# A change to a kernel

A Trainium2 kernel in Tile. Each change is traced through the code before it is run; then its result is given, and at the end why.

## The inputs

From the reference program:

~~~python
D_MODEL = 1024
BATCH = 1
SEQ = 512
DEPTH = 2
EPS = 1e-6
ROPE_THETA = 500000.0
Q_BLOCK = 128
D_FF = 2816
NEG_BIG = -1e30
FORCE_SCORE = 1e9
A_HEADS = 6
A_Q_RANK = 192
A_KV_RANK = 128
A_NOPE = 64
A_ROPE = 32
A_V = 64
B_HEADS = 6
B_KV_GROUPS = 2
B_HPG = B_HEADS // B_KV_GROUPS
B_DH = 64
B_ROT = B_DH // 4
CMP_LEN = 32
CMP_STRIDE = 16
SLC_LEN = 64
SLC_TOPN = 16
WINDOW = 512
C_HEADS = 4
C_DH = 32
C_ROT = C_DH // 4
MIX_WIDTH = A_HEADS * A_V + B_HEADS * B_DH + C_HEADS * 2 * C_DH
A_COLS = A_Q_RANK + A_KV_RANK + A_ROPE
B_COLS = B_HEADS * B_DH + 6 * B_KV_GROUPS * B_DH + 3 * B_HEADS
C_COLS = 3 * C_HEADS * 2 * C_DH
IN_COLS = A_COLS + B_COLS + C_COLS
kernel_name = 'hybrid_mla_nsa_diffattn_macaron'
~~~

The reference program's inputs, by name, type and shape:

~~~text
x: float32 [1, 512, 1024]
positions: int32 [1, 512]
ffn1_norm: float32 [2, 1024]
ffn1_wg: float32 [2, 1024, 2816]
ffn1_wu: float32 [2, 1024, 2816]
ffn1_wd: float32 [2, 2816, 1024]
mix_norm: float32 [2, 1024]
w_in: float32 [2, 1024, 2290]
mla_q_norm: float32 [2, 192]
mla_kv_norm: float32 [2, 128]
mla_w_uq: float32 [2, 192, 576]
mla_w_ukv: float32 [2, 128, 768]
nsa_pe_k: float32 [2, 32, 64]
nsa_pe_v: float32 [2, 32, 64]
nsa_phi_k1: float32 [2, 2048, 64]
nsa_phi_k2: float32 [2, 64, 64]
nsa_phi_v1: float32 [2, 2048, 64]
nsa_phi_v2: float32 [2, 64, 64]
diff_lq1: float32 [2, 32]
diff_lk1: float32 [2, 32]
diff_lq2: float32 [2, 32]
diff_lk2: float32 [2, 32]
diff_sub_norm: float32 [2, 64]
w_out: float32 [2, 1024, 1024]
ffn2_norm: float32 [2, 1024]
ffn2_wg: float32 [2, 1024, 2816]
ffn2_wu: float32 [2, 1024, 2816]
ffn2_wd: float32 [2, 2816, 1024]
final_norm: float32 [1024]
~~~

## The kernel

This version passes the check below. Lines that stand in the diff are not repeated here, as marked.

~~~python
import math
from contextlib import ExitStack
import concourse.bass as bass
import concourse.tile as tile
from concourse import mybir
from concourse._compat import with_exitstack
F32 = mybir.dt.float32
F32R = mybir.dt.float32r
BF16 = mybir.dt.bfloat16
I32 = mybir.dt.int32
AF = mybir.ActivationFunctionType
ALU = mybir.AluOpType
AX = mybir.AxisListType
P = 128
T = 512
NT = T // P
D = 1024
KD = D // P
DFF = 2816
# ... lines 20 to 25 stand in the diff
C_SCALE = 32.0 ** -0.5
INV_A = [float.fromhex(v) for v in (
    "0x1.0000000000000p+0", "0x1.c2ef780000000p-2", "0x1.8d27600000000p-3", "0x1.5dc95a0000000p-4",
    "0x1.3411900000000p-5", "0x1.0f53860000000p-6", "0x1.ddee9e0000000p-8", "0x1.a4ee400000000p-9",
    "0x1.72ba420000000p-10", "0x1.46831a0000000p-11", "0x1.1f91f00000000p-12", "0x1.fa8b860000000p-14",
    "0x1.be21880000000p-15", "0x1.88ec200000000p-16", "0x1.5a0f4e0000000p-17", "0x1.30c94e0000000p-18")]
INV_B = [float.fromhex(v) for v in (
    "0x1.0000000000000p+0", "0x1.8d27600000000p-3", "0x1.3411900000000p-5", "0x1.ddee9e0000000p-8",
    "0x1.72ba420000000p-10", "0x1.1f91f00000000p-12", "0x1.be21880000000p-15", "0x1.5a0f4e0000000p-17")]
INV_C = [float.fromhex(v) for v in (
    "0x1.0000000000000p+0", "0x1.3411900000000p-5", "0x1.72ba420000000p-10", "0x1.be21880000000p-15")]
T_POS = [(0, 0), (1, 0), (2, 0), (1, 384)]
C_ID, C_ONE, C_BLK, C_MSK, C_CM, C_C01, C_FRQ, C_SGN, C_END = 0, 128, 256, 384, 512, 640, 768, 771, 774
@with_exitstack
def tile_hybrid_trunk(ctx: ExitStack, tc: tile.TileContext, I, out, dbg=None):
# ... lines 41 to 47 stand in the diff
    sp = ctx.enter_context(tc.tile_pool(name="sp", bufs=1))
    pp = ctx.enter_context(tc.tile_pool(name="pp", bufs=1, space=bass.MemoryType.PSUM))
    dp = ctx.enter_context(tc.tile_pool(name="dp", bufs=1, space=bass.MemoryType.DRAM))
    uid = [0]
# ... lines 52 to 61 stand in the diff
        return sp.tile(list(shape), dt, tag=tag, name=nm(tag), bufs=bufs)
    def f32(ap):
        return ap.bitcast(F32) if ap.dtype == F32R else ap
    def split(src, hi, lo, scale=None):
        if scale is None:
            sc.copy(hi, src)
            ve.tensor_tensor(lo, src, f32(hi), op=ALU.subtract)
        else:
# ... lines 70 to 76 stand in the diff
        return hl
    def move(dst, src):
        sy.dma_start(f32(dst), f32(src))
    PASS = ((0, 0), (0, 1), (1, 0))
    def mm3(ps, pairs, first=True, last=True):
        n = len(pairs)
        for k, (w, x) in enumerate(pairs):
            for j, (a, b) in enumerate(PASS):
                pe.matmul(ps, w(a), x(b), start=first and k == 0 and j == 0, stop=last and k == n - 1 and j == 2)
    def rsqrt(ps, mul, out_scale=None, extra=None):
        ms = tmp()
        ve.tensor_scalar(ms, ps, mul, EPS, op0=ALU.mult, op1=ALU.add)
        y = tmp()
        sc.activation(y, ms, AF.Ln)
        sc.activation(y, y, AF.Exp, scale=-0.5)
        a = tmp()
        ve.scalar_tensor_tensor(a, y, -0.5, y, op0=ALU.mult, op1=ALU.mult)
        ve.tensor_tensor(a, a, ms, op=ALU.mult)
        r = small([P, T], "rstd", bufs=3)
        ve.scalar_tensor_tensor(r, a, 1.5, y, op0=ALU.add, op1=ALU.mult)
        return r
    cst = cp.tile([P, C_END], F32, name="cst")
    sy.dma_start(cst, I["consts"])
    ident = cst[:, C_ID:C_ID + P]
    ones = cst[:, C_ONE:C_ONE + P]
    blk = cst[:, C_BLK:C_BLK + P]
    cmask = cst[:, C_CM:C_CM + P].rearrange("p (i c) -> p i c", i=NT)
    c01 = cst[:, C_C01:C_C01 + P].rearrange("p (i c) -> p i c", i=NT)
    idb = cp.tile([P, P], BF16, name="idb")
    mskb = cp.tile([P, P], BF16, name="mskb")
    gp.tensor_copy(idb, ident)
# ... lines 108 to 143 stand in the diff
        for k in range(KD):
            t = btile()
            split(x[k], t[:, 0], t[:, 1], gains[:, gi, k:k + 1])
            hl.append(t)
            sq = tmp()
            sc.activation(sq, x[k], AF.Square)
            if acc is None:
                acc = sq
# ... lines 152 to 160 stand in the diff
        hs = []
        for f in range(KF):
# ... lines 163 to 169 stand in the diff
                pss.append(pj)
            if rs is None:
# ... lines 172 to 178 stand in the diff
            ht = btile()
# ... lines 180 to 186 stand in the diff
                mm3(py, [((lambda a, k=k, w=w: w[:, a, k * P:(k + 1) * P]),
                          (lambda b, k=k, c0=c0: hs[c0 + k][:, b])) for k in range(n)],
                    first=c0 == 0, last=c0 + n == KF)
            ve.scalar_tensor_tensor(x[m], py, 0.5, x[m], op0=ALU.mult, op1=ALU.add)
    SWAP16 = [(i + 16) % 32 for i in range(32)]
    SWAP8 = [i + 8 if i < 8 else i - 8 if i < 16 else i for i in range(32)]
    SWAP4 = [i + 4 if i < 4 else i - 4 if i < 8 else i for i in range(32)]
    def rope(dst, src, cos, sin, swap):
        sw = tmp()
        r0, r1 = dst[1]
        ve.stream_shuffle(sw[r0:r1], src, swap)
        ve.tensor_tensor(dst[0][r0:r1], src, cos[r0:r1], op=ALU.mult)
        gp.tensor_tensor(sw[r0:r1], sw[r0:r1], sin[r0:r1], op=ALU.mult)
        gp.tensor_tensor(dst[0][r0:r1], dst[0][r0:r1], sw[r0:r1], op=ALU.add)
    def tables(g, by=None):
        t = btile(F32)
        for j in range(2):
            sy.dma_start(t[:, j], tabs[g, j])
            if by is not None:
                gp.tensor_tensor(t[:, j], t[:, j], by, op=ALU.mult)
        return t[:, 0], t[:, 1]
    def to_natural(vt):
        ps = psum("s")
        for i in range(NT):
            pe.transpose(ps[:, i * P:(i + 1) * P], vt[:, i * P:(i + 1) * P], ident)
        v = btile(shape=(P, NT, 2, P))
        p4 = ps.rearrange("p (i h d) -> p i h d", i=NT, h=2)
        split(p4, v[:, :, :, 0:64], v[:, :, :, 64:128])
        return v
    def scores(passes):
        b, c = btile(F32), tmp()
        pn = [b[:, 0, 0:128], c[:, 0:256], b[:, 0, 128:512], b[:, 1]]
        sm = small([P, NT], "sm", bufs=4)
        for i in range(NT):
            n = (i + 1) * P
            ps = psum("s")
            for j, (q, k) in enumerate(passes):
                pe.matmul(ps[:, :n], q[:, i * P:n], k[:, :n], start=j == 0, stop=False)
            pe.matmul(ps[:, n - P:n], idb, mskb, start=False, stop=True)
            nmx = small([P, 1], "nmx", bufs=8)
            ve.reduce_max(nmx, ps[:, :n], axis=AX.X, negate=True)
# ... lines 228 to 234 stand in the diff
                bb, c = T_POS[j]
                if bb != b:
                    continue
                for i in range(j, NT):
                    o = c + (i - j) * P
                    pe.transpose(banks[b][:, o:o + P], pn[i][:, j * P:(j + 1) * P], ident)
            n = 2 * P if b == 2 else T
            split(banks[b][:, :n], pt[b][:, 0, :n], pt[b][:, 1, :n])
        return pt
    def weigh(po, pt, v, h, first, last):
        for j in reversed(range(NT)):
            b, c = T_POS[j]
            n = T - j * P
            f = first and j == NT - 1
            skip = first
            if f:
                pe.matmul(po[:, j * P:], v[:, j, h], pt[b][:, 0, c:c + n], start=True, stop=False, skip_group_check=skip)
            pe.matmul(po[:64, j * P:], v[:, j, h, 0:64], pt[b][:, 1, c:c + n], start=False, stop=False, skip_group_check=skip)
# ... lines 253 to 390 stand in the diff
            split(pt, ph[:, 0], ph[:, 1])
            xk = []
            xt = wp.tile([P, 2, WPAD], F32R, tag="whl", name=nm("whl"), bufs=3)
            for j in range(2):
                k = xt[:, j].rearrange("p (g n) -> p g n", g=2)
                for g in range(2):
                    move(k[0:64, g, 0:T], hl[64 * g:64 * g + 64, j])
                    move(k[0:64, g, T:], ph[:, j])
                    move(k[64:128, g, 0:T - 8], hl[64 * g:64 * g + 64, j, 8:])
                    move(k[64:128, g, T:T + 24], ph[:, j, 8:])
                xk.append(k.rearrange("p g (n b) -> p g n b", b=16))
            w = weights(phi[l])
            pj = psum("m")
            p3 = pj[:, :68].rearrange("p (g n) -> p g n", g=2)
            mm3(p3, [((lambda a, b=b: w[:, a, b * P:(b + 1) * P]), (lambda a, b=b: xk[a][:, :, :, b])) for b in range(8)])
            y1 = small([64, 2, 34], "y1", bufs=1)
            sc.copy(y1, p3[64:128])
            bias = small([64, 1], "cb")
            ve.tensor_tensor(bias, p3[0:64, 0, 32:33], y1[:, 0, 33:34], op=ALU.add)
            z = small([64, 2, 32], "cz", bufs=1)
            gp.memset(z, 0.0)
            ve.scalar_tensor_tensor(z[:, :, 0:31], p3[0:64, :, 0:31], bias, y1[:, :, 1:32], op0=ALU.add, op1=ALU.add)
            e = small([64, 2, 32], "ce", bufs=1)
            sc.activation(e, z, AF.Exp, scale=-1.0)
            ve.tensor_scalar(e, e, 1.0, None, op0=ALU.add)
            ve.reciprocal(e, e)
            ve.tensor_tensor(z, z, e, op=ALU.mult)
            zh = small([64, 2, 64], "czh", F32R)
            split(z.rearrange("p g c -> p (g c)"), zh[:, 0], zh[:, 1])
            return zh
        zk = compress(8, I["phi_k1"], I["pe_k"])
        zv = compress(9, I["phi_v1"], I["pe_v"])
        p2h = weights(I["phi2"][l], 64, 192)
        pj = psum("m")
        mm3(pj[:, :64], [((lambda a: p2h[:64, a, 0:128]), (lambda b: zk[:, b]))])
        kc = small([P, 2, 2, 32], "kc", F32R, bufs=1)
        split(pj[:, :64].rearrange("p (g c) -> p g c", g=2), kc[:, 0], kc[:, 1])
        pj = psum("m")
        for g in range(2):
            mm3(pj[:32, 64 * g:64 * g + 64], [((lambda a: zv[:, a, 32 * g:32 * g + 32]), (lambda b: p2h[:64, b, 128:192]))])
        vc = small([32, 2, P], "vc", F32R, bufs=1)
        split(pj[:32, :P].rearrange("p (g d) -> p g d", g=2), vc[:, :, 0:64], vc[:, :, 64:128])
        vca = small([P, 6, P], "vca", F32R, bufs=1)
        gp.memset(f32(vca), 0.0)
# ... lines 435 to 452 stand in the diff
            mx = small([P, 2, 6], "cmx")
            ve.reduce_max(mx, t4, axis=AX.X)
            ve.tensor_tensor(t4, t4, mx.unsqueeze(3).broadcast_to([P, 2, 6, 32]), op=ALU.subtract)
            sc.activation(t[:, :384], t[:, :384], AF.Exp)
            ve.reduce_sum(mx, t4, axis=AX.X)
            ve.reciprocal(mx, mx)
            gc = gate[:, i0:i0 + 2, 0:18].rearrange("p i (h b) -> p i h b", b=3)[:, :, :, 0]
            ve.tensor_tensor(mx, mx, gc, op=ALU.mult)
            gp.tensor_tensor(t4, t4, c01[:, i0:i0 + 2].unsqueeze(2).broadcast_to([P, 2, 6, 32]), op=ALU.mult)
            gp.tensor_tensor(t4, t4, mx.unsqueeze(3).broadcast_to([P, 2, 6, 32]), op=ALU.mult)
            for i in range(2):
                o = (i0 + i) * P
                pe.transpose(cb[0][:, o:o + P], t[:, i * 192:i * 192 + P], ident)
# ... lines 466 to 572 stand in the diff
        if dbg == "mix" and l == 0:
            break
        ffn(l, 3 * l + 2, I["ffn2_gu"], I["ffn2_d"])
    if dbg:
        for k in range(KD):
            sy.dma_start(out[:, k], x[k])
        return
    acc = None
    for k in range(KD):
        sq = tmp()
        sc.activation(sq, x[k], AF.Square)
        if acc is not None:
            gp.tensor_tensor(sq, sq, acc, op=ALU.add)
        acc = sq
    ps = psum("m")
    pe.matmul(ps, ones, acc, start=True, stop=True)
    rs = rsqrt(ps, 1.0 / D)
    for k in range(KD):
        o = tmp()
        ve.scalar_tensor_tensor(o, x[k], gains[:, 3 * L, k:k + 1], rs, op0=ALU.mult, op1=ALU.mult)
        sy.dma_start(out[:, k], o)
def _consts():
    import numpy as np
    c = np.zeros((P, C_END), np.float32)
    i = np.arange(P)
    c[:, C_ID:C_ID + P] = np.eye(P)
    c[:, C_ONE:C_ONE + P] = 1.0
    c[:, C_BLK:C_BLK + P] = (i[:, None] // 64 == i[None, :] // 64)
    c[:, C_MSK:C_MSK + P] = np.where(i[None, :] > i[:, None], -1e30, 0.0)
    for t in range(NT):
        q = t * P + i[:, None]
        j = np.arange(32)[None, :]
        ok = (16 * j + 31 <= q) & (j < 31)
        c[:, C_CM + 32 * t:C_CM + 32 * t + 32] = np.where(ok, 0.0, -1e30)
        c[:, C_C01 + 32 * t:C_C01 + 32 * t + 32] = ok
    for g, (inv, per) in enumerate(((INV_A, 32), (INV_B, 64), (INV_C, 32))):
        n = len(inv)
        for p in range(P):
            r = p % per
            if r < 2 * n:
                c[p, C_FRQ + g] = inv[r % n]
                c[p, C_SGN + g] = -1.0 if r < n else 1.0
    return c
def _lay(inputs):
    import numpy as np
    v = {k: np.asarray(a) for k, a in inputs.items()}
    o = {"consts": _consts()}
    o["xT"] = v["x"][0].T.reshape(KD, P, T).transpose(1, 0, 2)
    o["positions"] = v["positions"]
    g = [v[n][l] for l in range(L) for n in ("ffn1_norm", "mix_norm", "ffn2_norm")] + [v["final_norm"]]
    o["gains"] = np.stack(g).reshape(3 * L + 1, KD, P).transpose(2, 0, 1)
    for f in ("ffn1", "ffn2"):
        w = np.stack([v[f + "_wg"], v[f + "_wu"]], 1)
        o[f + "_gu"] = w.reshape(L, 2, KD, P, KF, P).transpose(0, 4, 1, 3, 2, 5).reshape(L, KF, 2, P, KD * P)
        o[f + "_d"] = v[f + "_wd"].reshape(L, KF, P, KD, P).transpose(0, 3, 2, 1, 4).reshape(L, KD, P, KF * P)
    B, C = 352, 352 + 1170
    cols = list(range(0, 128)) + list(range(128, 192)) + list(range(320, 352))
# ... lines 630 to 636 stand in the diff
    w = np.concatenate([wi[:, :, cols], wi[:, :, gates], pad, wi[:, :, rest]], 2)
    o["w_in"] = w.reshape(L, KD, P, 18, P).transpose(0, 3, 2, 1, 4).reshape(L, 18, P, KD * P)
    zero = np.zeros((L, 64), np.float32)
    o["mla_g"] = np.stack([v["mla_q_norm"][:, :P], np.concatenate([v["mla_q_norm"][:, P:], zero], 1), v["mla_kv_norm"]], 2)
    uq = v["mla_w_uq"].reshape(L, 192, 6, 96)
    o["w_uq"] = np.concatenate([uq[..., :64].reshape(L, 192, 384), uq[..., 64:].reshape(L, 192, 192)], 2)
    kvw = v["mla_w_ukv"].reshape(L, P, 6, 2, 64)
    o["w_ukv"] = kvw.transpose(0, 1, 3, 2, 4).reshape(L, P, 768)
    for n in "kv":
        ph = v[f"nsa_phi_{n}1"].reshape(L, 2, 2, 8, 64, 64)
        o[f"phi_{n}1"] = ph.transpose(0, 2, 4, 3, 1, 5).reshape(L, P, 8 * P)
        o[f"pe_{n}"] = v[f"nsa_pe_{n}"].transpose(0, 2, 1)
# ... lines 649 to 655 stand in the diff
def kernel(**inputs):
    import numpy as _np
    import concourse.bacc as _bacc
    import concourse.tile as _tile
    from concourse import mybir as _mybir
    from concourse.bass_utils import run_bass_kernel_spmd as _run
    nc = _bacc.Bacc("TRN2", target_bir_lowering=False, num_devices=1)
    arrays, args = {}, {}
    for name, a in _lay(inputs).items():
        arrays[f"in_{name}_dram"] = a
        args[name] = nc.dram_tensor(f"in_{name}_dram", a.shape, _mybir.dt.from_np(a.dtype), kind="ExternalInput").ap()
    out = nc.dram_tensor("out_0_dram", (P, KD, T), F32, kind="ExternalOutput").ap()
    with _tile.TileContext(nc) as tc:
        tile_hybrid_trunk(tc, args, out)
    r = _run(nc, [arrays], core_ids=[0])
    got = r.results[0]["out_0_dram"]
    return _np.ascontiguousarray(got.transpose(1, 0, 2).reshape(D, T).T[None])
~~~

## The check

Each version is built for the chip and then run in the instruction-level simulator with its race detector on. The run must end, and the outputs must be finite and agree with the reference within bounds. A version can fail by a data race, a semaphore race, a deadlock, NaN or inf, wrong values, a read of memory that it has not written, or a refusal by the build. The simulator fills memory that was never written with NaN and refuses most reads of bytes that still belong to an earlier tile. Tile gives a tile its slot at its first write; tiles of one tag take their slots in the order in which the code first writes them, while other ready work may be reordered; a deadlock over slots is found when the kernel is built.

## Change 1, to the kernel above

~~~diff
--- before.py
+++ after.py
@@ -20,6 +20,7 @@
 KF = DFF // P
 L = 2
 EPS = 1e-6
+NB = 35
 WPAD = 2 * (T + 32)
 A_SCALE = 96.0 ** -0.5
 B_SCALE = 64.0 ** -0.5
@@ -41,7 +42,6 @@
     nc = tc.nc
     pe, ve, sc, gp, sy = nc.tensor, nc.vector, nc.scalar, nc.gpsimd, nc.sync
     cp = ctx.enter_context(tc.tile_pool(name="cp", bufs=1))
-    xp = ctx.enter_context(tc.tile_pool(name="xp", bufs=1))
     wp = ctx.enter_context(tc.tile_pool(name="wp", bufs=1))
     bp = ctx.enter_context(tc.tile_pool(name="bp", bufs=1))
     tp = ctx.enter_context(tc.tile_pool(name="tp", bufs=1))
@@ -52,10 +52,15 @@
     def nm(s):
         uid[0] += 1
         return f"{s}_{uid[0]}"
-    def psum(tag, shape=(P, T)):
-        return pp.tile(list(shape), F32, tag=tag, name=nm("ps" + tag), bufs={"m": 3, "s": 3, "o": 2}[tag])
+    BANKS = {"m": 2, "s": 3, "t": 2, "o": 1}
+    ALL = "mstmstso"
+    turn = [0]
+    def psum(tags, shape=(P, T)):
+        turn[0] += 1
+        tag = tags[turn[0] % len(tags)]
+        return pp.tile(list(shape), F32, tag=tag, name=nm("ps" + tag), bufs=BANKS[tag])
     def btile(dt=F32R, shape=(P, 2, T)):
-        return bp.tile(list(shape), dt, tag="b", name=nm("b"), bufs=30)
+        return bp.tile(list(shape), dt, tag="b", name=nm("b"), bufs=NB)
     def tmp(dt=F32, shape=(P, T)):
         return tp.tile(list(shape), dt, tag="t", name=nm("t"), bufs=7)
     def small(shape, tag, dt=F32, bufs=2):
@@ -70,7 +75,7 @@
             sc.mul(hi, src, scale)
             ve.scalar_tensor_tensor(lo, src, scale, f32(hi), op0=ALU.mult, op1=ALU.subtract)
     def weights(src, rows=P, cols=8 * P):
-        raw = wp.tile([P, 8 * P], F32, tag="raw", name=nm("raw"), bufs=3)
+        raw = wp.tile([P, 8 * P], F32, tag="raw", name=nm("raw"), bufs=2)
         sy.dma_start(raw[:rows, :cols], src)
         hl = wp.tile([P, 2, WPAD], F32R, tag="whl", name=nm("whl"), bufs=3)
         split(raw[:rows, :cols], hl[:rows, 0, :cols], hl[:rows, 1, :cols])
@@ -108,36 +113,41 @@
     gp.tensor_copy(mskb, cst[:, C_MSK:C_MSK + P])
     gains = cp.tile([P, 3 * L + 1, KD], F32, name="gains")
     sy.dma_start(gains, I["gains"])
-    x = []
-    for k in range(KD):
-        t = xp.tile([P, T], F32, name=f"x{k}")
-        sy.dma_start(t, I["xT"][:, k])
-        x.append(t)
-    pos_i = tmp(I32)
-    sy.dma_start(pos_i, I["positions"].broadcast_to([P, T]))
-    pos = tmp()
-    ve.tensor_copy(pos, pos_i)
+    x = [None] * KD
+    xs = dp.tile([P, KD, T], F32, name="xs")
+    def load_x(src):
+        for k in range(0, KD, 2):
+            t = btile(F32)
+            for j in range(2):
+                sy.dma_start(t[:, j], src[:, k + j])
+                x[k + j] = t[:, j]
+    load_x(I["xT"])
     tabs = dp.tile([3, 2, P, T], F32, name="tabs")
-    for g in range(3):
-        ang, n, r = tmp(), tmp(), tmp()
-        ve.tensor_scalar(ang, pos, cst[:, C_FRQ + g:C_FRQ + g + 1], None, op0=ALU.mult)
-        ve.tensor_scalar(n, ang, 1.0 / (2 * math.pi), 12582912.0, op0=ALU.mult, op1=ALU.add)
-        ve.tensor_scalar(n, n, -12582912.0, None, op0=ALU.add)
-        c1 = 6.28125
-        c2 = float.fromhex("0x1.fb4p-10")
-        c3 = 2 * math.pi - c1 - c2
-        ve.scalar_tensor_tensor(r, n, -c1, ang, op0=ALU.mult, op1=ALU.add)
-        ve.scalar_tensor_tensor(r, n, -c2, r, op0=ALU.mult, op1=ALU.add)
-        ve.scalar_tensor_tensor(r, n, -c3, r, op0=ALU.mult, op1=ALU.add)
-        ve.tensor_scalar(r, r, 3.1415925, -3.1415925, op0=ALU.min, op1=ALU.max)
-        s, h = tmp(), tmp()
-        sc.activation(s, r, AF.Sin)
-        sc.activation(h, r, AF.Sin, scale=0.5)
-        ve.tensor_scalar(s, s, cst[:, C_SGN + g:C_SGN + g + 1], None, op0=ALU.mult)
-        ve.tensor_tensor(h, h, h, op=ALU.mult)
-        ve.tensor_scalar(h, h, -2.0, 1.0, op0=ALU.mult, op1=ALU.add)
-        sy.dma_start(tabs[g, 0], h)
-        sy.dma_start(tabs[g, 1], s)
+    def rotary():
+        pos_i = tmp(I32)
+        sy.dma_start(pos_i, I["positions"].broadcast_to([P, T]))
+        pos = tmp()
+        ve.tensor_copy(pos, pos_i)
+        for g in range(3):
+            ang, n, r = tmp(), tmp(), tmp()
+            ve.tensor_scalar(ang, pos, cst[:, C_FRQ + g:C_FRQ + g + 1], None, op0=ALU.mult)
+            ve.tensor_scalar(n, ang, 1.0 / (2 * math.pi), 12582912.0, op0=ALU.mult, op1=ALU.add)
+            ve.tensor_scalar(n, n, -12582912.0, None, op0=ALU.add)
+            c1 = 6.28125
+            c2 = float.fromhex("0x1.fb4p-10")
+            c3 = 2 * math.pi - c1 - c2
+            ve.scalar_tensor_tensor(r, n, -c1, ang, op0=ALU.mult, op1=ALU.add)
+            ve.scalar_tensor_tensor(r, n, -c2, r, op0=ALU.mult, op1=ALU.add)
+            ve.scalar_tensor_tensor(r, n, -c3, r, op0=ALU.mult, op1=ALU.add)
+            ve.tensor_scalar(r, r, 3.1415925, -3.1415925, op0=ALU.min, op1=ALU.max)
+            s, h = tmp(), tmp()
+            sc.activation(s, r, AF.Sin)
+            sc.activation(h, r, AF.Sin, scale=0.5)
+            ve.tensor_scalar(s, s, cst[:, C_SGN + g:C_SGN + g + 1], None, op0=ALU.mult)
+            ve.tensor_tensor(h, h, h, op=ALU.mult)
+            ve.tensor_scalar(h, h, -2.0, 1.0, op0=ALU.mult, op1=ALU.add)
+            sy.dma_start(tabs[g, 0], h)
+            sy.dma_start(tabs[g, 1], s)
     def norm_in(gi):
         hl = []
         acc = None
@@ -152,9 +162,10 @@
             else:
                 gp.tensor_tensor(sq, sq, acc, op=ALU.add)
                 acc = sq
-        ps = psum("m")
+        ps = psum("o")
         pe.matmul(ps, ones, acc, start=True, stop=True)
         return hl, ps
+    last_silu = [None]
     def ffn(l, gi, wgu, wd):
         xg, ps = norm_in(gi)
         rs = None
@@ -163,7 +174,7 @@
             w2 = [weights(wgu[l, f, j]) for j in range(2)]
             pss = []
             for j in range(2):
-                pj = psum("m")
+                pj = psum(ALL)
                 wj = w2[j]
                 mm3(pj, [((lambda a, k=k, wj=wj: wj[:, a, k * P:(k + 1) * P]),
                           (lambda b, k=k: xg[k][:, b])) for k in range(KD)])
@@ -172,7 +183,7 @@
                 rs = rsqrt(ps, 1.0 / D)
             g = tmp()
             ve.tensor_tensor(g, pss[0], rs, op=ALU.mult)
-            sc.activation(g, g, AF.Silu)
+            last_silu[0] = sc.activation(g, g, AF.Silu)
             u = tmp()
             ve.tensor_tensor(u, pss[1], rs, op=ALU.mult)
             gp.tensor_tensor(u, u, g, op=ALU.mult)
@@ -180,7 +191,7 @@
             split(u, ht[:, 0], ht[:, 1])
             hs.append(ht)
         for m in range(KD):
-            py = psum("m")
+            py = psum(ALL)
             for c0 in range(0, KF, 8):
                 n = min(8, KF - c0)
                 w = weights(wd[l, m, :, c0 * P:(c0 + n) * P], cols=n * P)
@@ -228,7 +239,7 @@
             sc.activation(pn[i], ps[:, :n], AF.Exp, bias=nmx, accum_out=sm[:, i:i + 1])
         return pn, sm
     def turned(pn):
-        banks = [psum("s") for _ in range(3)]
+        banks = [psum("t") for _ in range(3)]
         pt = [btile(), btile(), tmp(F32R, (P, 2, 2 * P))]
         for b in range(3):
             for j in range(NT):
@@ -253,138 +264,136 @@
             if not f:
                 pe.matmul(po[:, j * P:], v[:, j, h], pt[b][:, 0, c:c + n], start=False, stop=last and j == 0, skip_group_check=skip)
     def fold(po, dst, s):
-        t = tmp()
-        sc.copy(t[64 * s:64 * s + 64], po[64:128])
-        ve.tensor_tensor(dst[64 * s:64 * s + 64], po[0:64], t[64 * s:64 * s + 64], op=ALU.add)
+        d = dst[64 * s:64 * s + 64]
+        sc.copy(d, po[64:128])
+        ve.tensor_tensor(d, po[0:64], d, op=ALU.add)
+    def scale_rows(pn, f):
+        for i in range(NT):
+            if i < 2:
+                gp.tensor_scalar(pn[i], pn[i], f[:, i:i + 1], None, op0=ALU.mult)
+            else:
+                ve.tensor_scalar(pn[i], pn[i], f[:, i:i + 1], None, op0=ALU.mult)
     def mix(l):
         xg, ps = norm_in(3 * l + 1)
+        for k in range(KD):
+            sy.dma_start(xs[:, k], x[k])
         win = I["w_in"]
         rs = [None]
+        with tc.issue_after(last_silu[0].ins):
+            table_set = sc.preload_act_table_set("natural_log_exp_and_others")
         def project(c):
             w = weights(win[l, c])
             pj = psum("m")
             mm3(pj, [((lambda a, k=k: w[:, a, k * P:(k + 1) * P]), (lambda b, k=k: xg[k][:, b])) for k in range(KD)])
             if rs[0] is None:
-                rs[0] = rsqrt(ps, 1.0 / D)
+                with tc.issue_after(table_set.ins):
+                    rs[0] = rsqrt(ps, 1.0 / D)
             return pj
-        ot = []
+        def scaled(pj, by):
+            t = tmp()
+            ve.tensor_tensor(t, pj, by, op=ALU.mult)
+            return t
+        def halves(t, scale=None, n=P):
+            hl = btile()
+            split(t[:n], hl[:n, 0], hl[:n, 1], scale if scale is None or isinstance(scale, float) else scale[:n])
+            return hl
         mg = small([P, 3], "mg")
         sy.dma_start(mg, I["mla_g"][l])
-        ca = []
-        for c in range(3):
-            pj = project(c)
-            t = tmp()
-            ve.tensor_tensor(t, pj, rs[0], op=ALU.mult)
-            ca.append(t)
-        n1 = 64
-        sq = [tmp() for _ in range(3)]
-        ca_hl = []
-        for c, n in ((0, P), (1, n1), (2, P)):
-            sc.activation(sq[c][:n], ca[c][:n], AF.Square)
-            t = btile()
-            split(ca[c][:n], t[:n, 0], t[:n, 1], mg[:n, c:c + 1])
-            ca_hl.append(t)
-        pq = psum("m")
+        ca_hl, sq = [], []
+        for c, n in ((0, P), (1, 64), (2, P)):
+            t = scaled(project(c), rs[0])
+            q = tmp()
+            sc.activation(q[:n], t[:n], AF.Square)
+            sq.append(q)
+            ca_hl.append(halves(t, mg[:, c:c + 1], n))
+            if c == 1:
+                gps = psum("o")
+                for i in range(NT):
+                    pe.transpose(gps[:, i * 32:(i + 1) * 32], t[96:128, i * P:(i + 1) * P], ident[96:128, 96:128])
+                gate = small([P, NT, 32], "gate", bufs=1)
+                gf = gate.rearrange("p i c -> p (i c)")
+                sc.activation(gf, gps[:, :P], AF.Exp, scale=-1.0)
+                ve.tensor_scalar(gf, gf, 1.0, None, op0=ALU.add)
+                ve.reciprocal(gf, gf)
+                cosa, sina = tables(0)
+                kpe = tmp()
+                rope((kpe, (64, 96)), t[64:96], cosa, sina, SWAP16)
+                kp = btile()
+                split(kpe[64:96], kp[64:96, 0], kp[64:96, 1])
+        pq = psum("o")
         pe.matmul(pq, ones, sq[0], start=True, stop=False)
-        pe.matmul(pq, ones[:n1], sq[1][:n1], start=False, stop=True)
-        pk = psum("m")
-        pe.matmul(pk, ones, sq[2], start=True, stop=True)
+        pe.matmul(pq, ones[:64], sq[1][:64], start=False, stop=True)
         rq = rsqrt(pq, 1.0 / 192)
         ve.tensor_scalar(rq, rq, A_SCALE, None, op0=ALU.mult)
+        pk = psum("o")
+        pe.matmul(pk, ones, sq[2], start=True, stop=True)
         rk = rsqrt(pk, 1.0 / P)
-        gps = psum("m")
-        for i in range(NT):
-            pe.transpose(gps[:, i * 32:(i + 1) * 32], ca[1][96:128, i * P:(i + 1) * P], ident[96:128, 96:128])
-        gate = small([P, NT, 32], "gate", bufs=1)
-        gf = gate.rearrange("p i c -> p (i c)")
-        sc.activation(gf, gps[:, :P], AF.Exp, scale=-1.0)
-        ve.tensor_scalar(gf, gf, 1.0, None, op0=ALU.add)
-        ve.reciprocal(gf, gf)
-        cosa, sina = tables(0)
-        kpe = tmp()
-        rope((kpe, (64, 96)), ca[1][64:96], cosa, sina, SWAP16)
-        kp = btile()
-        split(kpe[64:96], kp[64:96, 0], kp[64:96, 1])
-        gp.tensor_tensor(cosa, cosa, rq, op=ALU.mult)
-        gp.tensor_tensor(sina, sina, rq, op=ALU.mult)
-        wq0 = weights(I["w_uq"][l, :P], P, 576)
-        wq1 = weights(I["w_uq"][l, P:], 64, 576)
-        wkv = weights(I["w_ukv"][l], P, 768)
-        def up_q(pj, c0, n):
-            mm3(pj, [((lambda a: wq0[:, a, c0:c0 + n]), (lambda b: ca_hl[0][:, b])),
-                     ((lambda a: wq1[:64, a, c0:c0 + n]), (lambda b: ca_hl[1][:64, b]))])
-        qr = []
-        for c0, n in ((384, P), (512, 64)):
-            pj = psum("m")
-            up_q(pj[:n], c0, n)
+        cosc, sinc = tables(2, rs[0])
+        dl = small([P, 4, 32], "dl", bufs=1)
+        sy.dma_start(dl, I["diff_l"][l:l + 1].broadcast_to([P, 4, 32]))
+        dn = small([P, 1], "dn")
+        sy.dma_start(dn, I["sub_norm"][l])
+        lam0 = 0.8 - 0.6 * math.exp(-0.3 * l)
+        ve.tensor_tensor(dl[:, 0:2], dl[:, 0:2], dl[:, 2:4], op=ALU.mult)
+        le = small([P, 2], "le")
+        ve.reduce_sum(le, dl[:, 0:2], axis=AX.X)
+        sc.activation(le, le, AF.Exp)
+        nlam = small([P, 1], "nlam")
+        ve.tensor_tensor(nlam, le[:, 1:2], le[:, 0:1], op=ALU.subtract)
+        ve.tensor_scalar(nlam, nlam, -lam0, None, op0=ALU.add)
+        ve.tensor_scalar(dn, dn, 1.0 - lam0, None, op0=ALU.mult)
+        cq, ck, cv = [], [], []
+        for c in range(12, 16):
             t = tmp()
-            rope((t, (0, n)), pj[:n], cosa, sina, SWAP16)
-            hl = btile()
-            split(t[:n], hl[:n, 0], hl[:n, 1])
-            qr.append(hl)
-        for a in range(3):
-            pj = psum("m")
-            up_q(pj, a * P, P)
-            t = tmp()
-            ve.tensor_tensor(t, pj, rq, op=ALU.mult)
-            qn = btile()
-            split(t, qn[:, 0], qn[:, 1])
-            pj = psum("m")
-            mm3(pj, [((lambda c: wkv[:, c, a * P:(a + 1) * P]), (lambda b: ca_hl[2][:, b]))])
-            t = tmp()
-            ve.tensor_tensor(t, pj, rk, op=ALU.mult)
-            kn = btile()
-            split(t, kn[:, 0], kn[:, 1])
-            pj = psum("m")
-            mm3(pj, [((lambda c: wkv[:, c, 384 + a * P:384 + (a + 1) * P]), (lambda b: ca_hl[2][:, b]))])
-            t = tmp()
-            ve.tensor_tensor(t, pj, rk, op=ALU.mult)
-            v = to_natural(t)
+            rope((t, (0, P)), project(c), cosc, sinc, SWAP4)
+            (cq if c < 14 else ck).append(halves(t, C_SCALE if c < 14 else None))
+        for a in range(2):
+            cv.append(to_natural(scaled(project(16 + a), rs[0])))
+        ot = []
+        for a in range(2):
             of = tmp()
             for s in range(2):
-                h = 2 * a + s
-                q, k = btile(), btile()
-                r = qr[h // 4]
-                move(q[0:64], qn[64 * s:64 * s + 64])
-                move(q[64:96], r[32 * (h % 4):32 * (h % 4) + 32])
-                move(k[0:64], kn[64 * s:64 * s + 64])
-                move(k[64:96], kp[64:96])
-                pn, sm = scores([(q[:96, b], k[:96, c]) for c, b in PASS])
-                ve.reciprocal(sm, sm)
-                for i in range(NT):
-                    gp.tensor_scalar(pn[i], pn[i], sm[:, i:i + 1], None, op0=ALU.mult)
-                pt = turned(pn)
+                pns = []
+                for m in range(2):
+                    r = 32 * (2 * s + m)
+                    b = btile()
+                    for j, (kj, qj) in enumerate(PASS):
+                        move(b[32 * j:32 * j + 32, 0], cq[a][r:r + 32, qj])
+                        move(b[32 * j:32 * j + 32, 1], ck[a][r:r + 32, kj])
+                    pn, sm = scores([(b[:96, 0], b[:96, 1])])
+                    ve.reciprocal(sm, sm)
+                    pns.append((pn, sm))
+                (p1, s1), (p2, s2) = pns
+                ve.tensor_scalar(s2, s2, nlam, None, op0=ALU.mult)
+                for j in range(NT):
+                    sc.mul(p2[j], p2[j], s2[:, j:j + 1])
+                    ve.scalar_tensor_tensor(p1[j], p1[j], s1[:, j:j + 1], p2[j], op0=ALU.mult, op1=ALU.add)
+                pt = turned(p1)
                 po = psum("o")
-                weigh(po, pt, v, s, True, True)
+                weigh(po, pt, cv[a], s, True, True)
                 fold(po, of, s)
-            o = btile()
-            split(of, o[:, 0], o[:, 1])
-            ot.append(o)
+            q = tmp()
+            sc.activation(q, of, AF.Square)
+            pj = psum("m")
+            pe.matmul(pj, blk, q, start=True, stop=True)
+            r = rsqrt(pj, 1.0 / 64)
+            ve.tensor_tensor(of, of, r, op=ALU.mult)
+            ot.append(halves(of, dn))
         cosb, sinb = tables(1, rs[0])
         def project_b(c):
-            pj = project(c)
             t = tmp()
-            rope((t, (0, P)), pj, cosb, sinb, SWAP8)
+            rope((t, (0, P)), project(c), cosb, sinb, SWAP8)
             return t
         qs = []
         for i in range(3):
-            t = project_b(3 + i)
-            hl = btile()
-            split(t, hl[:, 0], hl[:, 1], B_SCALE)
+            hl = halves(project_b(3 + i), B_SCALE)
             q = btile()
-            for g in range(2):
+            for s in range(2):
                 for j in range(2):
-                    move(q[64 * j:64 * j + 64, g], hl[64 * g:64 * g + 64, j])
-            qs.append(q)
+                    move(q[64 * j:64 * j + 64, s], hl[64 * s:64 * s + 64, j])
+                qs.append(q[:, s])
         def compress(c, phi, pe_t):
-            if c == 8:
-                t = project_b(c)
-            else:
-                pj = project(c)
-                t = tmp()
-                ve.tensor_tensor(t, pj, rs[0], op=ALU.mult)
-            hl = btile()
-            split(t, hl[:, 0], hl[:, 1])
+            hl = halves(project_b(c) if c == 8 else scaled(project(c), rs[0]))
             pt = small([64, 32], "pe", bufs=1)
             sy.dma_start(pt, pe_t[l])
             ph = small([64, 2, 32], "peh", F32R, bufs=1)
@@ -435,18 +444,28 @@
         for h in range(6):
             r = 32 * (h % 4)
             move(vca[r:r + 32, h], vc[:, h // 3])
+        kk, vv = [], []
+        for c in range(2):
+            hl = halves(project_b(6 + c))
+            kg = []
+            for g in range(2):
+                k = btile()
+                for s in range(2):
+                    move(k[64 * s:64 * s + 64], hl[64 * g:64 * g + 64])
+                kg.append(k)
+            kk.append(kg)
+        for c in range(2):
+            vv.append(to_natural(scaled(project(10 + c), rs[0])))
         pca = [btile(), btile()]
-        cb = [psum("o"), psum("o")]
+        cb = [psum("t"), psum("t")]
         for i0 in (0, 2):
             pj = psum("m")
             p4 = pj[:, :384].rearrange("p (i h c) -> p i h c", i=2, h=6)
             for i in range(2):
                 for h in range(6):
-                    g = h // 3
-                    ii = i0 + i
-                    q = qs[h % 3][:, g, ii * P:(ii + 1) * P]
-                    pe.matmul(p4[:, i, h], q, kc[:, 0, g], start=True, stop=False)
-                    pe.matmul(p4[:, i, h], q, kc[:, 1, g], start=False, stop=True)
+                    q = qs[h][:, (i0 + i) * P:(i0 + i + 1) * P]
+                    pe.matmul(p4[:, i, h], q, kc[:, 0, h // 3], start=True, stop=False)
+                    pe.matmul(p4[:, i, h], q, kc[:, 1, h // 3], start=False, stop=True)
             t = tmp()
             t4 = t[:, :384].rearrange("p (i h c) -> p i h c", i=2, h=6)
             ve.tensor_tensor(t4, p4, cmask[:, i0:i0 + 2].unsqueeze(2).broadcast_to([P, 2, 6, 32]), op=ALU.add)
@@ -466,107 +485,80 @@
                 pe.transpose(cb[1][:64, o:o + P], t[:, i * 192 + P:i * 192 + 192], ident)
         split(cb[0], pca[0][:, 0], pca[0][:, 1])
         split(cb[1][:64], pca[1][:64, 0], pca[1][:64, 1])
-        kk, vv = [], []
-        for c in range(2):
-            t = project_b(6 + c)
-            hl = btile()
-            split(t, hl[:, 0], hl[:, 1])
-            kg = []
-            for g in range(2):
-                k = btile()
-                for s in range(2):
-                    move(k[64 * s:64 * s + 64], hl[64 * g:64 * g + 64])
-                kg.append(k)
-            kk.append(kg)
-            pj = project(10 + c)
+        cosa, sina = tables(0, rq)
+        wq0 = weights(I["w_uq"][l, :P], P, 576)
+        wq1 = weights(I["w_uq"][l, P:], 64, 576)
+        def up_q(pj, c0, n):
+            mm3(pj, [((lambda a: wq0[:, a, c0:c0 + n]), (lambda b: ca_hl[0][:, b])),
+                     ((lambda a: wq1[:64, a, c0:c0 + n]), (lambda b: ca_hl[1][:64, b]))])
+        qr, qn = [], []
+        for c0, n in ((384, P), (512, 64)):
+            pj = psum("m")
+            up_q(pj[:n], c0, n)
             t = tmp()
-            ve.tensor_tensor(t, pj, rs[0], op=ALU.mult)
-            vv.append(to_natural(t))
-        for i in range(3):
-            of = tmp()
-            for g in range(2):
-                h = 3 * g + i
-                po = psum("o")
-                n = P if h < 4 else 64
-                pa = pca[h // 4]
-                pe.matmul(po, vca[:n, h], pa[:n, 0], start=True, stop=False)
-                pe.matmul(po[:64], vca[:n, h, 0:64], pa[:n, 1], start=False, stop=False)
-                for c in range(2):
-                    pn, sm = scores([(qs[i][:, g], kk[c][g][:, j]) for j in range(2)])
-                    ve.reciprocal(sm, sm)
-                    ve.tensor_tensor(sm, sm, gate[:, :, 3 * h + 1 + c], op=ALU.mult)
-                    for j in range(NT):
-                        gp.tensor_scalar(pn[j], pn[j], sm[:, j:j + 1], None, op0=ALU.mult)
-                    pt = turned(pn)
-                    weigh(po, pt, vv[c], g, False, c == 1)
-                fold(po, of, g)
-            o = btile()
-            split(of, o[:, 0], o[:, 1])
-            ot.append(o)
-        cosc, sinc = tables(2, rs[0])
-        dl = small([P, 4, 32], "dl", bufs=1)
-        sy.dma_start(dl, I["diff_l"][l:l + 1].broadcast_to([P, 4, 32]))
-        dn = small([P, 1], "dn")
-        sy.dma_start(dn, I["sub_norm"][l])
-        lam0 = 0.8 - 0.6 * math.exp(-0.3 * l)
-        ve.tensor_tensor(dl[:, 0:2], dl[:, 0:2], dl[:, 2:4], op=ALU.mult)
-        le = small([P, 2], "le")
-        ve.reduce_sum(le, dl[:, 0:2], axis=AX.X)
-        sc.activation(le, le, AF.Exp)
-        nlam = small([P, 1], "nlam")
-        ve.tensor_tensor(nlam, le[:, 1:2], le[:, 0:1], op=ALU.subtract)
-        ve.tensor_scalar(nlam, nlam, -lam0, None, op0=ALU.add)
-        ve.tensor_scalar(dn, dn, 1.0 - lam0, None, op0=ALU.mult)
-        for a in range(2):
-            hl = []
-            for c in range(2):
-                pj = project(12 + 2 * c + a)
-                t = tmp()
-                rope((t, (0, P)), pj, cosc, sinc, SWAP4)
-                b = btile()
-                split(t, b[:, 0], b[:, 1], C_SCALE if c == 0 else None)
-                hl.append(b)
-            pj = project(16 + a)
-            t = tmp()
-            ve.tensor_tensor(t, pj, rs[0], op=ALU.mult)
-            v = to_natural(t)
+            rope((t, (0, n)), pj[:n], cosa, sina, SWAP16)
+            qr.append(halves(t, None, n))
+        for a in range(3):
+            pj = psum("m")
+            up_q(pj, a * P, P)
+            qn.append(halves(scaled(pj, rq)))
+        wkv = weights(I["w_ukv"][l], P, 768)
+        for a in range(3):
+            pj = psum("m")
+            mm3(pj, [((lambda c: wkv[:, c, a * P:(a + 1) * P]), (lambda b: ca_hl[2][:, b]))])
+            kn = halves(scaled(pj, rk))
+            pj = psum("m")
+            mm3(pj, [((lambda c: wkv[:, c, 384 + a * P:384 + (a + 1) * P]), (lambda b: ca_hl[2][:, b]))])
+            v = to_natural(scaled(pj, rk))
             of = tmp()
             for s in range(2):
-                pns = []
-                for m in range(2):
-                    r = 32 * (2 * s + m)
-                    b = btile()
-                    for j, (kj, qj) in enumerate(PASS):
-                        move(b[32 * j:32 * j + 32, 0], hl[0][r:r + 32, qj])
-                        move(b[32 * j:32 * j + 32, 1], hl[1][r:r + 32, kj])
-                    pn, sm = scores([(b[:96, 0], b[:96, 1])])
-                    ve.reciprocal(sm, sm)
-                    pns.append((pn, sm))
-                (p1, s1), (p2n, s2) = pns
-                ve.tensor_scalar(s2, s2, nlam, None, op0=ALU.mult)
-                for j in range(NT):
-                    gp.tensor_scalar(p2n[j], p2n[j], s2[:, j:j + 1], None, op0=ALU.mult)
-                    ve.scalar_tensor_tensor(p1[j], p1[j], s1[:, j:j + 1], p2n[j], op0=ALU.mult, op1=ALU.add)
-                pt = turned(p1)
+                h = 2 * a + s
+                q, k = btile(), btile()
+                r = qr[h // 4]
+                move(q[0:64], qn[a][64 * s:64 * s + 64])
+                move(q[64:96], r[32 * (h % 4):32 * (h % 4) + 32])
+                move(k[0:64], kn[64 * s:64 * s + 64])
+                move(k[64:96], kp[64:96])
+                pn, sm = scores([(q[:96, b], k[:96, c]) for c, b in PASS])
+                ve.reciprocal(sm, sm)
+                scale_rows(pn, sm)
+                pt = turned(pn)
                 po = psum("o")
                 weigh(po, pt, v, s, True, True)
                 fold(po, of, s)
-            sq2 = tmp()
-            sc.activation(sq2, of, AF.Square)
-            pj = psum("m")
-            pe.matmul(pj, blk, sq2, start=True, stop=True)
-            r = rsqrt(pj, 1.0 / 64)
-            ve.tensor_tensor(of, of, r, op=ALU.mult)
-            o = btile()
-            split(of, o[:, 0], o[:, 1], dn)
-            ot.append(o)
-        for m in range(KD):
-            w = weights(I["w_out"][l, m])
-            py = psum("m")
-            mm3(py, [((lambda a, k=k: w[:, a, k * P:(k + 1) * P]), (lambda b, k=k: ot[k][:, b])) for k in range(KD)])
-            ve.tensor_tensor(x[m], py, x[m], op=ALU.add)
+            ot.append(halves(of))
+        for i in range(3):
+            of = tmp()
+            for s in range(2):
+                h = 2 * i + s
+                g = h // 3
+                po = None
+                for c in range(2):
+                    pn, sm = scores([(qs[h], kk[c][g][:, j]) for j in range(2)])
+                    ve.reciprocal(sm, sm)
+                    ve.tensor_tensor(sm, sm, gate[:, :, 3 * h + 1 + c], op=ALU.mult)
+                    scale_rows(pn, sm)
+                    pt = turned(pn)
+                    if po is None:
+                        po = psum("o")
+                        n = P if h < 4 else 64
+                        pa = pca[h // 4]
+                        pe.matmul(po, vca[:n, h], pa[:n, 0], start=True, stop=False)
+                        pe.matmul(po[:64], vca[:n, h, 0:64], pa[:n, 1], start=False, stop=False)
+                    weigh(po, pt, vv[c], g, False, c == 1)
+                fold(po, of, s)
+            ot.append(halves(of))
+        load_x(xs)
+        for c0, n in ((0, 2), (2, 3), (5, 3)):
+            for m in range(KD):
+                w = weights(I["w_out"][l, m, :, c0 * P:(c0 + n) * P], cols=n * P)
+                py = psum("m")
+                mm3(py, [((lambda a, k=k: w[:, a, k * P:(k + 1) * P]), (lambda b, k=k: ot[c0 + k][:, b])) for k in range(n)])
+                ve.tensor_tensor(x[m], py, x[m], op=ALU.add)
     for l in range(L):
         ffn(l, 3 * l, I["ffn1_gu"], I["ffn1_d"])
+        if l == 0:
+            rotary()
         if dbg == "ffn1" and l == 0:
             break
         mix(l)
@@ -630,7 +622,7 @@
     gates = list(range(B + 1152, B + 1170))
     wi = v["w_in"]
     pad = np.zeros((L, D, 14), np.float32)
-    bq = [B + 64 * h + d for i in range(3) for h in (i, i + 3) for d in range(64)]
+    bq = list(range(B, B + 384))
     kv = B + 384
     part = {n: list(range(kv + 128 * j, kv + 128 * j + 128)) for j, n in enumerate(("kc", "vc", "ks", "vs", "kw", "vw"))}
     rest = list(range(192, 320)) + bq + part["ks"] + part["kw"] + part["kc"] + part["vc"] + part["vs"] + part["vw"] + list(range(C, C + 768))
@@ -649,7 +641,7 @@
     o["phi2"] = np.concatenate([v["nsa_phi_k2"], v["nsa_phi_k2"], v["nsa_phi_v2"]], 2)
     o["diff_l"] = np.stack([v["diff_lq1"], v["diff_lq2"], v["diff_lk1"], v["diff_lk2"]], 1)
     o["sub_norm"] = np.concatenate([v["diff_sub_norm"], v["diff_sub_norm"]], 1)[:, :, None]
-    rows = list(range(384)) + [384 + 64 * h + d for i in range(3) for h in (i, i + 3) for d in range(64)] + list(range(768, 1024))
+    rows = list(range(768, 1024)) + list(range(768))
     wo = v["w_out"][:, rows]
     o["w_out"] = wo.reshape(L, KD, P, KD, P).transpose(0, 3, 2, 1, 4).reshape(L, KD, P, KD * P)
     return {k: np.ascontiguousarray(a) for k, a in o.items()}
~~~

### Trace

1. Hunks, in order.
   - `NB = 35` becomes the bufs of tag "b"; pool xp goes.
   - `psum` takes a string of tags; banks are m 2, s 3, t 2, o 1; `turn` counts calls. Tag "raw" drops from 3 to 2 bufs.
   - x moves into "b" tiles through `load_x`, with a DRAM tile `xs`; the tables move into `rotary()`.
   - `norm_in` uses "o"; ffn uses `ALL`; Silu's instruction is kept.
   - `turned` takes three "t" tiles; `fold` writes into dst; `scale_rows` is new.
   - `mix` is reordered: gates, then the C heads, compression, the A heads, the B heads, then `load_x(xs)` and w_out in three groups. A table preload is added.
   - `bq` and `rows` change on the host.

2. SBUF space. Tag "b" grows by 5 × 4096 = 20480 bytes per partition. xp gave back 8 × 2048 = 16384 and "raw" 4096, also 20480. The net is zero. PSUM: 2+3+2+1 = 8 banks, exactly what one partition has.

3. Does `psum(ALL)` ever ask for "o" while `norm_in`'s ps still holds the one "o" bank? `tag = tags[turn[0] % len(tags)]`, and index 7 of "mstmstso" is o.
   - First ffn: the norm is turn 1, f=0 takes turns 2 and 3, tags t and m, then `rsqrt(ps, ...)` is called. The ffn makes 1+44+8 = 53 calls.
   - mix: 7 up to pk, 8 for cq/ck/cv, 50 in the C loop, 19 up to the i0 loop's end, 5 for qr/qn, 57 in A, 90 in B, 24 in w_out: 260, turns 54 to 313.
   - ffn2's norm is turn 314, then 315 and 316 give m and s. Layer 1: norm 367, then m and s; norm 680, then s and t.
   The bank is never asked for that early.

4. `turned` has three tiles on two "t" banks. For b=0 the transposes are written, then `split(banks[b]...)` reads them; likewise b=1; b=2 takes its slot at its first transpose, after the split of b=0 can finish. That closes. The pair `cb` holds both t banks through the i0 loop, where no other "t" tile is written.

5. "o" in mix: ps is read by `rs[0] = rsqrt(ps, 1.0 / D)` in the first `project`; gps follows and is read by the Exp; pq is read by `rq = rsqrt(pq, 1.0 / 192)` before pk is first written. One bank is enough. In the B loop `po` is written after `turned` of c=0 and is kept across c=1, with no other "o" between.

6. "b" in ffn: x 4, xg 8, hs 22 make 34 of 35. In the prologue of mix, hs is released; x is released after `sy.dma_start(xs[:, k], x[k])`. Nothing there binds at once.

7. The reorder changes lifetimes of small tags too. `rsqrt` ends with `r = small([P, T], "rstd", bufs=3)`, a line the diff leaves alone. How many "rstd" tiles live at once in mix?
   - Slot 1: `rs[0]`, written in `project(0)`.
   - Slot 2: `rq`, from pq.
   - Slot 3: `rk`, from pk.
   - Then, in the C loop at a=0: `r = rsqrt(pj, 1.0 / 64)`, a fourth tile of the tag.
   The ffn's rs is already dead, so it does not count.

8. Is any of the three finished before that fourth write? Later readers in the new order:
   - rs[0]: `cosb, sinb = tables(1, rs[0])`, `scaled(project(c), rs[0])` in compress(9), and the vv lines, all below the C loop.
   - rq: `cosa, sina = tables(0, rq)` and `halves(scaled(pj, rq))`, further below.
   - rk: `kn = halves(scaled(pj, rk))` in the A loop, further below still.
   All three have readers after the C loop. In the old order A came first, so rq and rk were dead when the C heads called `rsqrt`, leaving rs[0] and r. The old text therefore fitted in three.

9. Could the scheduler run one tile's last readers ahead of `r`? Follow the slots.
   - `ve.tensor_tensor(of, of, r, op=ALU.mult)` needs r; then `ot.append(halves(of, dn))` first writes a "b" tile from of. So ot[0]'s "b" tile is first written only after r.
   - `tables(1, rs[0])` begins `t = btile(F32)`, a later tile of tag "b". Tiles of one tag are first written in code order, so its load follows ot[0]'s first write, and its `gp.tensor_tensor(t[:, j], t[:, j], by, ...)`, the read of rs[0], follows that. rs[0] is not released before r is written.
   - `tables(0, rq)` also takes a "b" tile, later than ot[0]. rq is held likewise.
   - rk is read in `scaled`, which writes a "t" tile. Earlier in "t" order stands `project_b`'s dst tile, first written by `ve.tensor_tensor(dst[0][r0:r1], src, cos[r0:r1], ...)`, with cos from `tables(1, rs[0])`. So rk's read waits for cosb, hence for ot[0], hence for r.
   The cycle is closed: r waits for a "rstd" slot, and each slot's release waits for r. No reordering breaks it, whichever slot r might take.

10. Does any alias spare a slot? `ve.tensor_scalar(rq, rq, A_SCALE, ...)` is in place on the same tile; cosc has rs[0] multiplied in, but rs[0] itself is used again. `small` passes `bufs=bufs` straight to `sp.tile`, so three is the real number. Nothing spares one.

11. Remaining places. `fold` copies po[64:128] into d and adds po[0:64]: only one input is from PSUM, so the VectorE limit of one PSUM tensor holds. `scale_rows` runs on SBUF tiles, legal for GpSimd. The head order is consistent: `bq` is plain, qs[h] is head h, `g = h // 3`, and `rows` puts C first, then A and B, as ot is filled. The w_out groups 0–1, 2–4 and 5–7 cover eight k. `rotary()` writes tabs before the first `tables` read. The preload's signature is not printed; the Trainium skill does not say.

12. Weighing. The "rstd" cycle is certain in the first mix, on every schedule. The values look right but would never be reached. The forecast is a slot deadlock reported when the kernel is built: four tiles live in a tag of three.

Verdict before the run: it deadlocks (chance of passing: 4 in 100).

### Result

The version deadlocked.

~~~text
DeadlockException: Deadlock detected!
Tile cz_586_3700 (needed by I-3701, InstMemset from kernel.py::420) is waiting for a slot of tag 'cz' of pool 'sp' (bufs=1); all of that tag's slots are held by cz_570_3598.
Tile vca_1945_11676 (needed by I-11677, InstMemset from kernel.py::443) is waiting for a slot of tag 'vca' of pool 'sp' (bufs=1); all of that tag's slots are held by vca_595_3733.
Tile pe_1912_11485 (needed by I-11486, InstDMACopy from kernel.py::398) is waiting for a slot of tag 'pe' of pool 'sp' (bufs=1); all of that tag's slots are held by pe_578_3644.
Tile peh_579_3646 (needed by I-3647, InstTensorCopy from kernel.py::72) is waiting for a slot of tag 'peh' of pool 'sp' (bufs=1); all of that tag's slots are held by peh_563_3544.
Tile whl_558_3506 (needed by I-3507, InstTensorCopy from kernel.py::72) is waiting for a slot of tag 'whl' of pool 'wp' (bufs=3); all of that tag's slots are held by whl_537_3374, whl_544_3418, whl_551_3462.
Tile raw_573_3609 (needed by I-3610, InstDMACopy from kernel.py::79) is waiting for a slot of tag 'raw' of pool 'wp' (bufs=2); all of that tag's slots are held by raw_557_3504, raw_565_3564.
Tile rstd_462_3117 (needed by I-3118, InstTensorScalarPtr from kernel.py::101) is waiting for a slot of tag 'rstd' of pool 'sp' (bufs=3); all of that tag's slots are held by rstd_321_2497, rstd_347_2612, rstd_352_2625.
If the tiles on a line above must be live at the same time, raise bufs= for their tag or give some of them another tag.
  line 660, in kernel: with _tile.TileContext(nc) as tc:
~~~

## Trying a fix

Steps 7 to 9 found this: the message's rstd_462 is the C loop's r, and holders rstd_321, rstd_347 and rstd_352 are rs[0], rq and rk. The short-lived r needs space outside "rstd"; a "t" tile supplies it without enlarging SBUF.

~~~diff
--- before.py
+++ after.py
@@ -89,5 +89,5 @@
             for j, (a, b) in enumerate(PASS):
                 pe.matmul(ps, w(a), x(b), start=first and k == 0 and j == 0, stop=last and k == n - 1 and j == 2)
-    def rsqrt(ps, mul, out_scale=None, extra=None):
+    def rsqrt(ps, mul, keep=True):
         ms = tmp()
         ve.tensor_scalar(ms, ps, mul, EPS, op0=ALU.mult, op1=ALU.add)
@@ -98,5 +98,5 @@
         ve.scalar_tensor_tensor(a, y, -0.5, y, op0=ALU.mult, op1=ALU.mult)
         ve.tensor_tensor(a, a, ms, op=ALU.mult)
-        r = small([P, T], "rstd", bufs=3)
+        r = small([P, T], "rstd", bufs=3) if keep else tmp()
         ve.scalar_tensor_tensor(r, a, 1.5, y, op0=ALU.add, op1=ALU.mult)
         return r
@@ -377,5 +377,5 @@
             pj = psum("m")
             pe.matmul(pj, blk, q, start=True, stop=True)
-            r = rsqrt(pj, 1.0 / 64)
+            r = rsqrt(pj, 1.0 / 64, keep=False)
             ve.tensor_tensor(of, of, r, op=ALU.mult)
             ot.append(halves(of, dn))
~~~

The "rstd" tag then holds only rs[0], rq and rk in mix, which fits three. At the C norm the "t" tag holds at most of, q, ms, y, a and r, six of seven, and r dies before later projections need the ring. SBUF stays unchanged. The remaining risk is a second fault hidden behind the build's deadlock, such as in the "b" lifetimes or the values of the reordered mix; the counts speak against the first. Chance of passing: 84 in 100.

The patched version passed the check.

The run confirms that moving the C loop's r out of "rstd" clears the deadlock and that no second fault stops the check; the patched version was not run on a chip. The patch cures the fault for the check and keeps the whole reorder. It gives up one of the seven "t" slots while r lives. Raising "rstd" to four would also break the cycle, at 2048 bytes more per partition; no run tested that.

## Why change 1 failed

The rule that decides the case is Tile's: tiles of one tag are first written in the order in which the code writes them, so a reader that depends on a later tile of a tag cannot run ahead of the first writes of that tag's earlier tiles to free a slot. The slot count comes from `bufs=3` in the code.

Before the change the A heads came first, so `rq` and `rk` had no readers left when the C heads called `rsqrt`.

The message's lines on the other tags are likely queues behind this wait, since the repair leaves those tags alone and passes.

On a chip. The build stops while the instructions are being ordered, so no program exists and nothing reaches a chip.

The trace in hindsight. Steps 7 to 9 decided it and hold, and the result bears out the slot deadlock of step 12. The recounts hold too: 20480 bytes on both sides in step 2, 53 and 260 calls and turns 54 to 313 in step 3, 34 of 35 tiles in step 6.

Step 6 did not count "b" inside `mix` beyond its prologue, and step 11 left the preload's signature open. The patched version passes with both unchanged, which settles them for the check. Step 12 named no second fault, and none showed. The further tags in the message were not foreseen by name.

To carry over. When blocks of a Tile kernel are reordered, recount for each tag, those allocated inside helpers included, how many earlier tiles still have readers below each new tile's first write. Where they fill all of the tag's slots, check whether the last readers of one of them can run before the new tile gets its slot.
